# Decoder trunk with attention, gating, convolution and a mixture-of-experts feed-forward

A Trainium2 kernel in raw Bass, and a series of changes to it. Each change is traced through the code, then its result is given.

The kernel carries 256 tokens of width 1024, held as two 128-row tiles in SBUF, through mixing and feed-forward layers and then a routed mixture of experts. The sync engine streams weight tiles into a ring of 7 slots, and the scalar and vector engines split each unit of 1024 columns into a high and a low part that the tensor engine multiplies in three passes. Norm transposes, projections, attention scores and outputs, and expert products share the eight PSUM banks, which the scalar and vector engines read out. The expert part is a runtime loop over `jobs`, each of which gathers up to 128 tokens, runs 21 weight tiles and combines the previous job's output. The engines run separate instruction streams, ordered only by counting semaphores such as `gather_done`, `o_done`, `o_ready` and `zeroed`.

## The inputs

The reference program's inputs, by name, type and shape:

~~~text
x: float32 [1, 256, 1024]
norm_mix: float32 [2, 1024]
norm_ffn: float32 [2, 1024]
w_in_ab: float32 [1, 1024, 2816]
gmlp_v_gain: float32 [1, 256]
gmlp_ws: float32 [1, 4, 128, 128]
gmlp_bs: float32 [1, 4, 128]
dil_q_gain: float32 [1, 64]
dil_k_gain: float32 [1, 64]
w_out_ab: float32 [1, 512, 1024]
ffn_w_gate: float32 [1, 1024, 2816]
ffn_w_up: float32 [1, 1024, 2816]
ffn_w_down: float32 [1, 2816, 1024]
w_in_cd: float32 [1, 1024, 3072]
moba_q_gain: float32 [1, 64]
moba_k_gain: float32 [1, 64]
conv_w: float32 [1, 3, 256]
w_out_cd: float32 [1, 1024, 1024]
router_w: float32 [1, 1024, 8]
moe_w_gate: float32 [1, 8, 1024, 3584]
moe_w_up: float32 [1, 8, 1024, 3584]
moe_w_down: float32 [1, 8, 3584, 1024]
~~~

## The kernel

This version passes the check below. Parts that the changes do not touch are left out, as marked.

~~~python
from contextlib import ExitStack
import numpy as np
import concourse.bass as bass
from concourse import mybir
F32 = mybir.dt.float32
F32R = mybir.dt.float32r
BF16 = mybir.dt.bfloat16
I32 = mybir.dt.int32
ACT = mybir.ActivationFunctionType
ALU = mybir.AluOpType
AX = mybir.AxisListType
P = 128
SEQ, D = 256, 1024
TT = SEQ // P
KD = D // P
HD = 64
HH = HD // 2
GW = 256
GG = 4
HEADS = 12
QW = HEADS * HD
CW = 256
FF = 2816
FE = 3584
NE = 8
EPS = 1e-6
QSCALE = HD ** -0.5
NEG = -1e30
RING = 7
TILE = 4096
UNIT = 1024
SPLITS = 4
SLAB = 512
SLABS = FE // SLAB
JOB_TILES = 3 * SLABS
JOB_UNITS = JOB_TILES * TILE // UNIT
JOBS_MAX = NE + 3
JCOLS = JOBS_MAX + 1
C_ID, C_IOTA, C_UP, C_ONE = 0, 128, 256, 384
C_COS, C_SIN, C_LT = 512, 640, 768
C_COLS = C_LT + 64
M_DIL0, M_DIL1, M_CAUSAL = 0, 384, 1152
M_COLS = M_CAUSAL + 256
R_MIX, R_FFN, R_BS, R_CONV = 0, 16, 32, 36
R_ROWS = R_CONV + 6
B_DQ, B_DK, B_MQ, B_MK, B_GV = 0, 64, 128, 192, 256
# ... lines 47 to 110 left out
def decoder_trunk(nc, x, norm_mix, norm_ffn, w_in_ab, gmlp_v_gain, gmlp_ws, gmlp_bs, dil_q_gain, dil_k_gain,
# ... lines 112 to 115 left out
    U_MOE, T_MOE = len(units), len(tiles)
# ... lines 117 to 120 left out
    with ExitStack() as ctx:
        base = (nc.sbuf_base + 31) // 32 * 32
        place = [base]
        def at(name, shape, dt, offset):
            return nc.alloc_sbuf_tensor_at(name, [P, *shape], dt, offset=offset)
# ... lines 126 to 185 left out
        ps = ctx.enter_context(nc.psum_tensor("psum", [P, 8, 512], F32))
        ident = cst[:, C_ID:C_ID + P]
        ones = cst[:, C_ONE:C_ONE + P]
        def sem(name):
            return ctx.enter_context(nc.semaphore(name))
# ... lines 191 to 225 left out
        SS, MS, SD, RS = 0, 2, 4, 6
        HSS, HMS, HSD, HRS, HN = 16, 72, 128, 184, 56
        MX, NM, LS, RL = 240, 264, 288, 312
# ... lines 229 to 232 left out
        T_TMP, T_POS, T_OVER, T_OIDX, T_W, T_Q, T_JP, T_JG = 96, 112, 136, 144, 152, 176, 192, 216
        T_F, T_JUNK, T_CMP, T_CMP2 = 240, 248, 256, 384
        T_GTOK, T_GSLOT = 512, 514
        def bank(b, cols=512):
            return ps[:, b, 0:cols]
# ... lines 238 to 242 left out
        def part(buf, u, w):
            return buf[:, u % SPLITS, :].rearrange("p (k f) -> p k f", f=w)
        def split_hi(act, u):
            if u >= U_MOE:
                return
            t, w = units[u][0], units[u][4]
            act.wait_ge(slot_loaded[t % RING], 16 * (t // RING + 1))
            if u >= SPLITS:
                act.wait_ge(unit_used, u - SPLITS + 1)
            act.activation(part(wh, u, w), raw_unit(u), ACT.Copy).then_inc(hi_ready, 1)
# ... lines 253 to 259 left out
        def moe_raw(i, q):
            return raw[:, i % RING, q * UNIT:(q + 1) * UNIT]
# ... lines 262 to 277 left out
        ROPE_HEADS = 3
        ROPE_PARTS = TT * HEADS // ROPE_HEADS
# ... lines 280 to 319 left out
        def _(sp):
            sp.dma_start(xres[:, :, :], x[0].rearrange("(t p) d -> p t d", p=P)).then_inc(x_loaded, 16)
            sp.dma_start(cst[:, :], const_f32).then_inc(const_loaded, 16)
            sp.dma_start(par_rows[R_MIX:R_MIX + 16, :], norm_mix.rearrange("l (k p) -> (l k) p", p=P)).then_inc(par_loaded, 16)
            sp.dma_start(par_rows[R_FFN:R_FFN + 16, :], norm_ffn.rearrange("l (k p) -> (l k) p", p=P)).then_inc(par_loaded, 16)
# ... lines 325 to 337 left out
            def job_loads(e, j, static_first):
                for i, (kind, s) in enumerate(job_steps):
                    if static_first and i < RING:
                        sp.wait_ge(lo_ready, tile_last[T_MOE - RING + i] + 1)
                    else:
                        sp.wait_ge(lo_ready, j * JOB_UNITS + (U_MOE + (i - RING + 1) * (TILE // UNIT)))
                    if kind == "d":
                        src = moe_w_down[0, e, s * SLAB:(s + 1) * SLAB, :]
                        dst = raw[:, i % RING, :].rearrange("p (k f) -> p k f", k=4)
                    else:
                        w = moe_w_gate if kind == "g" else moe_w_up
                        src = w[0, e, :, s * SLAB:(s + 1) * SLAB]
                        dst = raw[:, i % RING, :].rearrange("p (k f) -> p k f", k=KD)
                    if len(src.shape) == 3:
                        src = src.rearrange("o (k p) f -> p (o k) f", p=P)
                    else:
                        src = src.rearrange("(k p) f -> p k f", p=P)
                    sp.dma_start(dst, src).then_inc(slot_loaded[i % RING], 16)
            job_loads(0, 0, True)
            with sp.Fori(1, NE - 1) as j:
                job_loads(bass.ds(j, 1), j, False)
# ... lines 359 to 367 left out
        def _(pool):
            pool.dma_start(msk[:, :], const_mask).then_inc(masks_loaded, 16)
            pool.wait_ge(ws_loaded, 16)
            pool.affine_select(out=ws_in[:, :, :], in_=ws_in[:, :, :], compare_op=ALU.is_ge, fill=0.0, base=0,
                               pattern=[[0, GG], [-1, P]], channel_multiplier=1).then_inc(ws_masked, 1)
            n = [0]
            def step(ins):
                n[0] += 1
                ins.then_inc(pool_chain, 1)
                pool.wait_ge(pool_chain, n[0])
            def rope_k(layer):
                pool.wait_ge(head_rstd, layer + 1)
                pool.wait_ge(rope_ready, layer + 1)
                for part_ in range(ROPE_PARTS):
                    rope_part(pool, step, tmp[:, 1, :], 1, part_, k_roped)
            def rope_tables(gq, gk):
                for n, g in enumerate((gq, gk)):
                    gain = rowpar[:, g:g + HD]
                    for half in range(2):
                        lo = half * HH
                        hi = HH - lo
                        last = pool.tensor_tensor(
                            rope_t[:, 2 * n + 1, :, lo:lo + HH],
                            cst[:, C_SIN:C_SIN + TT * HD].rearrange("p (t d) -> p t d", t=TT)[:, :, lo:lo + HH],
                            gain[:, hi:hi + HH].unsqueeze(1).broadcast_to([P, TT, HH]), ALU.mult)
                    last = pool.tensor_tensor(
                        rope_t[:, 2 * n, :, :],
                        cst[:, C_COS:C_COS + TT * HD].rearrange("p (t d) -> p t d", t=TT),
                        gain.unsqueeze(1).broadcast_to([P, TT, HD]), ALU.mult)
                last.then_inc(rope_ready, 1)
            pool.wait_ge(row_ready, 1)
            pool.wait_ge(const_loaded, 16)
            rope_tables(B_DQ, B_DK)
            rope_k(0)
            pool.wait_ge(q_roped, 1)
            pool.wait_ge(k_roped, 1)
            rope_tables(B_MQ, B_MK)
            rope_k(1)
            pool.wait_ge(cv_z, 1)
            pool.wait_ge(cv_copied, 2)
            conv_s = rowpar[:, B_GV:B_GV + SEQ]
            taps = [colpar[:, R_CONV + 2 * t:R_CONV + 2 * t + 2] for t in range(3)]
            for c in range(2):
                step(pool.tensor_scalar(conv_y[:, c, :], conv_z[:, c, :], taps[2][:, c:c + 1], None, ALU.mult))
            for back in (1, 2):
                for c in range(2):
                    step(pool.tensor_scalar(conv_s[:, 0:SEQ - back], conv_z[:, c, 0:SEQ - back],
                                            taps[2 - back][:, c:c + 1], None, ALU.mult))
                    step(pool.tensor_tensor(conv_y[:, c, back:SEQ], conv_y[:, c, back:SEQ],
                                            conv_s[:, 0:SEQ - back], ALU.add))
            pool.tensor_tensor(conv_y[:, :, :], conv_y[:, :, :], conv_b[:, :, :], ALU.mult).then_inc(cv_ready, 1)
            pool.wait_ge(ct_lo, 6)
            pool.memset(rt[:, T_GSLOT:T_GSLOT + 1], 0.0)
            pool.memset(rt[:, T_JP:T_JP + TT * JCOLS], -1.0)
            pool.memset(rt[:, T_JG:T_JG + TT * JCOLS], 0.0).then_inc(zeroed, 1)
            pool.memset(pick_t[:, :, :].bitcast(F32), 0.0)
            pool.wait_ge(xs_lo_ready, 1)
            for t in (y_hi[:, :], y_lo[:, :]):
                ins = pool.memset(t.bitcast(F32), 0.0)
            ins.then_inc(zeroed, 1)
        @block.tensor
        def _(pe):
            def three(out_, sh, sl, mh_, ml_, start, stop):
                pe.matmul(out_, sh, mh_, start=start, stop=False)
                pe.matmul(out_, sh, ml_, start=False, stop=False)
                return pe.matmul(out_, sl, mh_, start=False, stop=stop)
            def setup():
                pe.wait_ge(const_loaded, 16)
                pe.wait_ge(par_loaded, 64)
                pe.transpose(ps[:, 0, 0:R_ROWS], par_rows[0:R_ROWS, :], cst[0:R_ROWS, 0:R_ROWS]).then_inc(setup_pe, 1)
            def setup_rows():
                pe.wait_ge(rows_loaded, 80)
                pe.matmul(bank(3), cst[0:1, C_ONE:C_ONE + P], row_src[0:1, :], start=True, stop=True).then_inc(setup_pe, 1)
            def setup_ws():
                pe.wait_ge(ws_masked, 1)
                for g in range(GG):
                    mm = pe.transpose(ps[:, 2, g * P:(g + 1) * P], ws_in[:, g, :], ident)
                mm.then_inc(setup_pe, 1)
            def norm_T(n):
                for q in range(4):
                    pe.wait_ge(xs_act, 2 * n + q // 2 + 1)
                    pe.wait_ge(xs_dve, 2 * n + q // 2 + 1)
                    for kk in range(2):
                        for t in range(TT):
                            k = 2 * q + kk
                            mm = pe.transpose(ps[:, 4 + q, (kk * TT + t) * P:(kk * TT + t + 1) * P],
                                              xs[:, t, k * P:(k + 1) * P], ident)
                    mm.then_inc(xt_done, 1)
            def project(u0, u1, layer):
                u, c = u0, 0
                while u < u1:
                    t = units[u][0]
                    ncol = tiles[t][2]
                    b = (c % 2) * 2
                    if c == 1 and layer == 0:
                        pe.wait_ge(wsT_ready, 1)
                        pe.wait_ge(row_ready, 1)
                    if c >= 2:
                        pe.wait_ge(proj_act, read_act[layer][c - 2])
                        pe.wait_ge(proj_dve, read_dve[layer][c - 2])
                    while u < u1 and units[u][0] == t:
                        _, r0, n, _, w = units[u]
                        pe.wait_ge(lo_ready, u + 1)
                        for r in range(n):
                            k = r0 + r
                            if c == 0 and k % 2 == 0:
                                pe.wait_ge(xt_lo, 8 * layer + k // 2 + 1)
                            for tt in range(TT):
# ... lines 476 to 481 left out
            def heads_T(layer):
                pe.wait_ge(q_roped, layer + 1)
                for r in range(6):
                    if r == 3:
                        pe.wait_ge(k_roped, layer + 1)
                    if r == 4:
                        pe.wait_ge(proj_act, (6, 11)[layer])
                        pe.wait_ge(proj_dve, (5, 10)[layer])
                    which, b0 = divmod(r, 3)
                    for bb in range(2):
                        for t in range(TT):
                            blk = 2 * b0 + bb
                            c0 = which * QW + blk * P
                            mm = pe.transpose(ps[:, (4 + r) % 8, (bb * TT + t) * P:(bb * TT + t + 1) * P],
                                              pqk[:, t, c0:c0 + P], ident)
                    mm.then_inc(qkT_done, 1)
            def gmlp():
                pe.wait_ge(gv_ready, 1)
                pe.wait_ge(wsT_ready, 1)
                pe.wait_ge(qkT_dve, 3)
                pe.wait_ge(qkT_act, 3)
                for t in range(TT):
                    for g in range(GG):
                        c = (t * GG + g) * HD
                        mm = pe.matmul(ps[:, 6, c:c + HD], ws_t[:, g, :], uv[:, t, GW + g * HD:GW + (g + 1) * HD],
                                       start=True, stop=True)
                mm.then_inc(gy_done, 1)
            def attention(layer):
                items = heads_of[layer]
                o0 = 8 * layer
                for n in range(10):
                    if n < 8:
                        tt, hs = items[n]
                        keys = P * (tt + 1)
                        if n == 0:
                            pe.wait_ge(qkT_act, 3 * layer + 3)
                            pe.wait_ge(qkT_dve, 3 * layer + 3)
                        if n >= 2:
                            pe.wait_ge(max_ready, o0 + n - 1)
                        for seg, h in enumerate(hs):
                            lo = (h % 2) * HD
                            mm = pe.matmul(scores_psum(n, seg, keys), qT[lo:lo + HD, h // 2, tt * P:(tt + 1) * P],
                                           kT[lo:lo + HD, h // 2, 0:keys], start=True, stop=True)
                        mm.then_inc(s_done, 1)
                        if n == 0 and layer == 0:
                            gmlp()
                    if 1 <= n <= 8:
                        m = n - 1
                        tt, hs = items[m]
                        pe.wait_ge(p_ready, o0 + m + 1)
                        if m >= 1:
                            pe.wait_ge(pT_ready, o0 + m)
                        nb = 3 * (tt + 1)
                        for b in range(nb):
                            mm = pe.transpose(ps[:, 4 + b // 4, (b % 4) * P:(b % 4 + 1) * P],
                                              probs[:, m % 2, b * P:(b + 1) * P], ident)
                        mm.then_inc(pT_done, 1)
                    if n >= 2:
                        m = n - 2
                        tt, hs = items[m]
                        pe.wait_ge(pT_ready, o0 + m + 1)
                        if m >= 2:
                            pe.wait_ge(o_ready, o0 + m - 1)
                        if m == 1 and layer == 0:
                            pe.wait_ge(gcat_ready, 1)
                        for seg, h in enumerate(hs):
                            for kb in range(tt + 1):
                                b = seg * (tt + 1) + kb
                                if layer == 0:
                                    o = ps[:, 7 - m % 2, 0:HD]
                                    st, sp_ = b == 0, b == 3 * (tt + 1) - 1
                                else:
                                    o = ps[:, 7 - m % 2, seg * HD:(seg + 1) * HD]
                                    st, sp_ = kb == 0, kb == tt
                                mm = pe.matmul(o, probs_t[:, m % 2, b * P:(b + 1) * P],
                                               pv[:, kb, h * HD:(h + 1) * HD], start=st, stop=sp_)
                        mm.then_inc(o_done, 1)
            def cat_T(layer):
                pe.wait_ge(o_ready, 8 * (layer + 1))
                pe.wait_ge(max_ready, 8 * (layer + 1))
                for r in range(2 + layer):
                    for bb in range(2):
                        for t in range(TT):
                            blk = 2 * r + bb
                            src = cat_ab[:, t, blk * P:(blk + 1) * P] if layer == 0 else cat_c[t][:, blk * P:(blk + 1) * P]
                            mm = pe.transpose(ps[:, r, (bb * TT + t) * P:(bb * TT + t + 1) * P], src, ident)
                    mm.then_inc(ct_done, 1)
            def out_projection(layer):
                u0, u1 = (first["out_ab"], first["ffn"]) if layer == 0 else (first["out_cd"], first["moe"])
                pe.wait_ge(ct_lo, (2, 6)[layer])
                pe.wait_ge(pT_ready, 8 * (layer + 1))
                for u in range(u0, u1):
# ... lines 574 to 582 left out
            def ffn():
                u = first["ffn"]
                for s in range(len(widths) + 1):
                    if s < len(widths):
                        for bb in range(widths[s] // P):
# ... lines 588 to 590 left out
                            for which in range(2):
                                pe.wait_ge(lo_ready, u + 1)
                                o = ps[:, b % 4, which * SEQ:(which + 1) * SEQ]
                                for k in range(KD):
                                    if b == 0 and which == 0 and k % 2 == 0:
                                        pe.wait_ge(xt_lo, 4 + k // 2 + 1)
                                    mm = three(o, part(wh, u, P)[:, k, :], part(wl, u, P)[:, k, :],
# ... lines 598 to 646 left out
            for tt in range(TT):
                for k in range(KD):
                    if tt == 0 and k % 2 == 0:
                        pe.wait_ge(xt_lo, 12 + k // 2 + 1)
                    sl = slice(tt * P, tt * P + P)
# ... lines 652 to 655 left out
            sel = [rt[:, T_SEL + t * NE:T_SEL + (t + 1) * NE] for t in range(TT)]
            up = cst[:, C_UP:C_UP + P]
            pe.matmul(ps[:, 1, 0:8], up, sel[0], start=True, stop=True)
            pe.matmul(ps[:, 1, 8:16], ones, sel[0], start=True, stop=False)
            pe.matmul(ps[:, 1, 8:16], up, sel[1], start=False, stop=True)
            pe.matmul(ps[:, 1, 16:24], ones, sel[0], start=True, stop=False)
            pe.matmul(ps[:, 1, 16:24], ones, sel[1], start=False, stop=True).then_inc(cnt_done, 1)
            def gather(j1):
                pe.wait_ge(pick_ready, j1 + 1)
                for k in range(KD):
                    o = ps[:, 1 if k < 4 else 3, (k % 4) * P:(k % 4 + 1) * P]
                    for t in range(TT):
                        pe.matmul(o, xs_hi[:, t, k * P:(k + 1) * P], pick[:, t, :], start=t == 0, stop=False)
                        mm = pe.matmul(o, xs_lo[:, t, k * P:(k + 1) * P], pick[:, t, :], start=False, stop=t == TT - 1)
                    if k % 4 == 3:
                        mm.then_inc(gather_done, 1)
            def combine(j):
                pe.wait_ge(y_dve, j + 1)
                pe.wait_ge(xg_lo_ready, 2 * j + 2)
                for n, b in enumerate((5, 4, 3, 1)):
                    t, half = divmod(n, 2)
                    cs = slice(half * 512, half * 512 + 512)
                    pe.matmul(bank(b), pick_t[:, t, :], y_hi[:, cs], start=True, stop=False)
                    mm = pe.matmul(bank(b), pick_t[:, t, :], y_lo[:, cs], start=False, stop=True)
                mm.then_inc(comb_done, 1)
            def transpose_h(j, i):
                pe.wait_ge(h_ready, SLABS * j + (i + 1))
                if i >= 1:
                    pe.wait_ge(hT_lo, SLABS * j + i)
                for c in range(4):
                    mm = pe.transpose(ps[:, 4, c * P:(c + 1) * P], mh[:, i % 2, c * P:(c + 1) * P], ident)
                mm.then_inc(hT_done, 1)
            pe.wait_ge(xs_lo_ready, 1)
            gather(0)
            pe.wait_ge(zeroed, 2)
            for half in range(2):
                mm = pe.matmul(bank(6 + half), pick_t[:, 0, :], y_hi[:, 0:512], start=True, stop=True)
            mm.then_inc(y_zeroed, 1)
            pe.wait_ge(meta_ready, 1)
            jobs = pe.value_load(meta[0:1, 0:1], min_val=NE, max_val=JOBS_MAX)
            with pe.Fori(0, jobs) as j:
                for v, (kind, i) in enumerate(job_steps):
                    if kind == "g" and i == 1:
                        pe.wait_ge(comb_added, j + 1)
                    if kind == "g" and i >= 2:
                        pe.wait_ge(silu_ready, SLABS * j + (i - 1))
                    if kind == "u" and i >= 2:
                        pe.wait_ge(h_ready, SLABS * j + (i - 1))
                    if kind == "d" and i == 0:
                        pe.wait_ge(y_dve, j + 1)
                    if kind == "d":
                        pe.wait_ge(hT_lo, SLABS * j + (i + 1))
                    for q in range(4):
                        w = 4 * v + q
                        pe.wait_ge(lo_ready, j * JOB_UNITS + (U_MOE + w + 1))
                        if v == 0 and q % 2 == 0:
                            pe.wait_ge(xg_lo_ready, 2 * j + (q // 2 + 1))
                        if kind == "d":
                            for half in range(2):
                                cs = slice(half * 512, half * 512 + 512)
                                mm = three(bank(6 + half), mh_hi[:, q, :], mh_lo[:, q, :], wh[:, w % SPLITS, cs],
                                           wl[:, w % SPLITS, cs], i == 0 and q == 0, i == SLABS - 1 and q == 3)
                        else:
                            b = (0 if kind == "g" else 2) + i % 2
                            for r in range(2):
                                k = 2 * q + r
                                cs = slice(r * 512, r * 512 + 512)
                                mm = three(bank(b), xg_hi[:, k, :], xg_lo[:, k, :], wh[:, w % SPLITS, cs],
                                           wl[:, w % SPLITS, cs], k == 0, k == KD - 1)
                        mm.then_inc(unit_used, 1)
                    if kind == "g" and i == 0:
                        combine(j)
                    if kind == "g" and i >= 1:
                        transpose_h(j, i - 1)
                    if kind == "g" and i == 2:
                        for t in range(TT):
                            pe.transpose(ps[:, 5, t * P:(t + 1) * P], pick[:, t, :].bitcast(F32), ident)
                        for t in range(TT):
                            mm = pe.matmul(ps[:, 5, TT * P:TT * P + 1], pick[:, t, :].bitcast(F32),
                                           rt[:, T_GTOK + t:T_GTOK + t + 1], start=t == 0, stop=t == TT - 1)
                        mm.then_inc(pickT_done, 1)
                    if kind == "d" and i == SLABS - 2:
                        transpose_h(j, SLABS - 1)
                        gather(j + 1)
            combine(jobs)
        @block.scalar
        def _(act):
            def norm(n):
                act.preload_act_table(ACT.Sqrt)
                if n == 0:
                    act.wait_ge(x_loaded, 16)
                else:
                    act.wait_ge(res_added, n)
                act.activation(xs[:, 0, :], xres[:, 0, :], ACT.Square, accum_out=small[:, SS:SS + 1]).then_inc(sq_act, 1)
                act.wait_ge(ms_ready, n + 1)
                act.activation(small[:, SD:SD + 2], small[:, MS:MS + 2], ACT.Sqrt).then_inc(std_ready, 1)
                act.wait_ge(rstd_ready, n + 1)
                for half in range(2):
                    cs = slice(half * 512, half * 512 + 512)
                    act.activation(xs[:, 0, cs], xres[:, 0, cs], ACT.Copy, scale=small[:, RS:RS + 1]).then_inc(xs_act, 1)
                if n == 0:
                    for u in range(SPLITS):
                        split_hi(act, u)
                    act.wait_ge(col_ready, 1)
                for q in range(4):
                    act.wait_ge(xt_done, 4 * n + q + 1)
                    for kk in range(2):
                        k = 2 * q + kk
                        g = gain_rows[n] + k
                        ins = act.activation(act_hi[:, k, :], ps[:, 4 + q, kk * SEQ:(kk + 1) * SEQ], ACT.Copy,
                                             scale=colpar[:, g:g + 1])
                    ins.then_inc(xt_hi, 1)
            def project(u0, u1, layer):
                u, c = u0, 0
                while u < u1:
                    t = units[u][0]
                    ncol = tiles[t][2]
                    b = (c % 2) * 2
                    while u < u1 and units[u][0] == t:
                        split_hi(act, u + SPLITS)
                        u += 1
                    act.wait_ge(unit_used, u)
                    m = col_tiles[layer][c]
                    if m == "g":
                        act.activation(uv[:, 0, :], bank(b), ACT.Gelu_apprx_tanh)
                        act.activation(uv[:, 1, :], bank(b + 1), ACT.Gelu_apprx_tanh).then_inc(proj_act, 1)
                    else:
                        dst = pqk[:, 0, m * 512:m * 512 + ncol] if m < 3 else pv[:, 0, (m - 3) * 512:(m - 3) * 512 + ncol]
                        act.activation(dst, bank(b, ncol), ACT.Copy).then_inc(proj_act, 1)
                    if m == 2:
# ... lines 786 to 800 left out
            def attention(layer):
                o0 = 8 * layer
                for n in range(9):
                    if n < 8:
                        tt, hs = heads_of[layer][n]
                        keys = P * (tt + 1)
                        act.wait_ge(max_ready, o0 + n + 1)
                        for seg in range(3 if layer else 1):
                            w = keys if layer else 3 * keys
                            v = probs[:, n % 2, seg * w:(seg + 1) * w]
                            c = 3 * n + seg
                            ins = act.activation(v, v, ACT.Exp, bias=small[:, NM + c:NM + c + 1],
                                                 accum_out=small[:, LS + c:LS + c + 1])
                        ins.then_inc(p_ready, 1)
                    if n >= 1:
                        m = n - 1
                        nb = 3 * (heads_of[layer][m][0] + 1)
                        act.wait_ge(pT_done, o0 + m + 1)
                        if m >= 2:
                            act.wait_ge(o_done, o0 + m - 1)
                        act.activation(probs_t[:, m % 2, 0:nb * P],
                                       ps[:, 4:6, :].rearrange("p b f -> p (b f)")[:, 0:nb * P],
                                       ACT.Copy).then_inc(pT_ready, 1)
            def cat_T(layer):
                for r in range(2 + layer):
                    act.wait_ge(ct_done, 2 * layer + r + 1)
                    act.activation(act_hi[:, 2 * r:2 * r + 2, :],
                                   ps[:, r, :].rearrange("p (b f) -> p b f", b=2), ACT.Copy).then_inc(ct_hi, 1)
# ... lines 829 to 855 left out
            attention(0)
            cat_T(0)
            for u in range(first["out_ab"], first["ffn"]):
                split_hi(act, u + SPLITS)
            act.wait_ge(router_loaded, 16)
            act.activation(router_hi[:, :, :], router[:, :, :], ACT.Copy).then_inc(router_hi_ready, 1)
            norm(1)
            act.preload_act_table(ACT.Silu)
            ffn()
            norm(2)
            project(first["in_cd"], first["conv"], 1)
            for z in range(3):
                for c in range(2):
                    split_hi(act, first["conv"] + 2 * z + c + SPLITS)
                act.wait_ge(unit_used, first["conv"] + 2 * z + 2)
                if z != 1:
                    act.activation(conv_z[:, :, :] if z == 0 else conv_b[:, :, :],
                                   ps[:, 4 + z, :].rearrange("p (c f) -> p c f", c=2), ACT.Copy).then_inc(cv_copied, 1)
            heads_T(1)
            attention(1)
            cat_T(1)
            for u in range(first["out_cd"], first["moe"]):
                split_hi(act, u + SPLITS)
            norm(3)
            act.wait_ge(xs_act, 8)
            act.wait_ge(xs_dve, 8)
            act.activation(xs_hi[:, :, :], xs[:, :, :], ACT.Copy).then_inc(xs_hi_ready, 1)
            act.preload_act_table(ACT.Exp)
            act.wait_ge(diff_ready, 1)
            act.activation(rt[:, T_EXP:T_EXP + 2], rt[:, T_DIFF:T_DIFF + 2], ACT.Exp).then_inc(exp_ready, 1)
            act.preload_act_table(ACT.Silu)
            def gathered(j1):
                for k in range(KD):
                    if k % 4 == 0:
                        act.wait_ge(gather_done, 2 * j1 + (k // 4 + 1))
                    g = gain_rows[3] + k
                    ins = act.activation(xg_hi[:, k, :], ps[:, 1 if k < 4 else 3, (k % 4) * P:(k % 4 + 1) * P], ACT.Copy,
                                         scale=colpar[:, g:g + 1])
                    if k % 4 == 3:
                        ins.then_inc(xg_hi_ready, 1)
            def turned_h(j, i):
                act.wait_ge(hT_done, SLABS * j + (i + 1))
                act.activation(mh_hi[:, :, :], ps[:, 4, :].rearrange("p (c f) -> p c f", c=4), ACT.Copy).then_inc(hT_hi, 1)
            def y_out(j):
                act.wait_ge(unit_used, j * JOB_UNITS + U_MOE)
                for half in range(2):
                    act.activation(y_hi[:, half * 512:(half + 1) * 512], bank(6 + half), ACT.Copy,
                                   scale=rt[:, T_GSLOT:T_GSLOT + 1]).then_inc(y_act, 1)
            gathered(0)
            act.wait_ge(y_zeroed, 1)
            act.wait_ge(meta_ready, 1)
            jobs = act.value_load(meta[0:1, 0:1], min_val=NE, max_val=JOBS_MAX)
            with act.Fori(0, jobs) as j:
                for w in range(SPLITS):
                    moe_split_hi(act, j, w)
                y_out(j)
                for v, (kind, i) in enumerate(job_steps):
                    for w in range(4 * v + SPLITS, min(4 * v + 4 + SPLITS, JOB_UNITS)):
                        moe_split_hi(act, j, w)
                    if kind == "g":
                        act.wait_ge(unit_used, j * JOB_UNITS + (U_MOE + 4 * v + 4))
                        if i >= 2:
# ... lines 918 to 921 left out
                        if i == 2:
                            act.wait_ge(pickT_done, j + 1)
                            act.activation(pick_t[:, :, :], ps[:, 5, 0:TT * P].rearrange("p (t f) -> p t f", t=TT), ACT.Copy)
                            act.activation(rt[:, T_GSLOT:T_GSLOT + 1], ps[:, 5, TT * P:TT * P + 1],
                                           ACT.Copy).then_inc(pickT_ready, 1)
                    if kind == "d" and i == SLABS - 2:
                        turned_h(j, SLABS - 1)
                        gathered(j + 1)
            y_out(jobs)
        @block.vector
        def _(dve):
# ... lines 933 to 937 left out
            def norm(n):
                if n == 0:
                    dve.wait_ge(x_loaded, 16)
                else:
                    dve.wait_ge(res_added, n)
                link(dve.tensor_tensor_reduce(xs[:, 1, :], xres[:, 1, :], xres[:, 1, :], 1.0, 0.0, ALU.mult, ALU.add,
                                              small[:, SS + 1:SS + 2]))
                dve.wait_ge(sq_act, n + 1)
                dve.tensor_scalar(small[:, MS:MS + 2], small[:, SS:SS + 2], 1.0 / D, EPS, ALU.mult,
                                  ALU.add).then_inc(ms_ready, 1)
                dve.wait_ge(std_ready, n + 1)
                dve.reciprocal(small[:, RS:RS + 2], small[:, SD:SD + 2]).then_inc(rstd_ready, 1)
                dve.wait_ge(rstd_ready, n + 1)
                for half in range(2):
                    cs = slice(half * 512, half * 512 + 512)
                    dve.tensor_scalar(xs[:, 1, cs], xres[:, 1, cs], small[:, RS + 1:RS + 2], None,
                                      ALU.mult).then_inc(xs_dve, 1)
                if n == 0:
                    dve.wait_ge(setup_pe, 1)
                    dve.tensor_copy(colpar[:, 0:R_ROWS], ps[:, 0, 0:R_ROWS]).then_inc(col_ready, 1)
                    for u in range(SPLITS):
                        split_lo(dve, u)
                    dve.wait_ge(col_ready, 1)
                for q in range(4):
                    dve.wait_ge(xt_hi, 4 * n + q + 1)
                    for kk in range(2):
                        k = 2 * q + kk
                        g = gain_rows[n] + k
                        ins = dve.scalar_tensor_tensor(
                            out=act_lo[:, k, :], in0=ps[:, 4 + q, kk * SEQ:(kk + 1) * SEQ], scalar=colpar[:, g:g + 1],
                            in1=act_hi[:, k, :].bitcast(F32), op0=ALU.mult, op1=ALU.subtract)
                    ins.then_inc(xt_lo, 1)
                if n == 0:
                    dve.wait_ge(setup_pe, 2)
                    for c in (B_DQ, B_MQ):
                        dve.tensor_scalar(rowpar[:, c:c + HD], ps[:, 3, c:c + HD], QSCALE, None, ALU.mult)
                    dve.tensor_copy(rowpar[:, B_DK:B_DK + HD], ps[:, 3, B_DK:B_DK + HD])
                    dve.tensor_copy(rowpar[:, B_MK:512], ps[:, 3, B_MK:512]).then_inc(row_ready, 1)
# ... lines 976 to 1036 left out
            def attention(layer):
                o0 = 8 * layer
                dve.wait_ge(masks_loaded, 16)
                for n in range(10):
                    if n < 8:
                        tt, hs = heads_of[layer][n]
                        keys = P * (tt + 1)
                        dve.wait_ge(s_done, o0 + n + 1)
                        if n >= 2:
                            dve.wait_ge(pT_done, o0 + n - 1)
                        if layer == 0:
                            m0 = (M_DIL0, M_DIL1)[tt]
                            link(dve.tensor_tensor_reduce(
                                probs[:, n % 2, 0:3 * keys].rearrange("p (s k) -> p s k", s=3), scores_psum_all(n, keys),
                                msk[:, m0:m0 + 3 * keys].rearrange("p (s k) -> p s k", s=3), 1.0, NEG, ALU.add, ALU.max,
                                small[:, MX + 3 * n:MX + 3 * n + 1]))
                            dve.tensor_scalar(small[:, NM + 3 * n:NM + 3 * n + 1], small[:, MX + 3 * n:MX + 3 * n + 1],
                                              -1.0, None, ALU.mult).then_inc(max_ready, 1)
                        else:
                            m0 = M_CAUSAL + P - tt * P
                            for seg in range(3):
                                ins = dve.tensor_tensor_reduce(
                                    probs[:, n % 2, seg * keys:(seg + 1) * keys], scores_psum(n, seg, keys),
                                    msk[:, m0:m0 + keys], 1.0, NEG, ALU.add, ALU.max,
                                    small[:, MX + 3 * n + seg:MX + 3 * n + seg + 1])
                            link(ins)
                            dve.tensor_scalar(small[:, NM + 3 * n:NM + 3 * n + 3], small[:, MX + 3 * n:MX + 3 * n + 3],
                                              -1.0, None, ALU.mult).then_inc(max_ready, 1)
                    if n == 1 and layer == 0:
                        dve.wait_ge(gy_done, 1)
                        y = ps[:, 6, :].rearrange("p (t g d) -> p t g d", t=TT, g=GG)
                        for g in range(GG):
                            ins = dve.scalar_tensor_tensor(
                                out=cat_ab[:, :, g * HD:(g + 1) * HD], in0=y[:, :, g, :],
                                scalar=colpar[:, R_BS + g:R_BS + g + 1], in1=uv[:, :, g * HD:(g + 1) * HD],
                                op0=ALU.add, op1=ALU.mult)
                        ins.then_inc(gcat_ready, 1)
                    if n >= 2:
                        m = n - 2
                        tt, hs = heads_of[layer][m]
                        ns = 3 if layer else 1
                        c = 3 * m
                        dve.wait_ge(p_ready, o0 + m + 1)
                        link(dve.reciprocal(small[:, RL + c:RL + c + ns], small[:, LS + c:LS + c + ns]))
                        dve.wait_ge(o_done, o0 + m + 1)
                        if layer == 0:
                            d0 = GW + (m % 4) * HD
                            dve.tensor_scalar(cat_ab[:, tt, d0:d0 + HD], ps[:, 7 - m % 2, 0:HD], small[:, RL + c:RL + c + 1],
                                              None, ALU.mult).then_inc(o_ready, 1)
                        else:
                            d0 = (hs[0] - hs[0] % 2) * HD
                            dst = cat_c[tt][:, d0:d0 + 6 * HD].rearrange("p (s d) -> p s d", s=3)
                            dve.tensor_tensor(dst[:, :, (hs[0] % 2) * HD:(hs[0] % 2 + 1) * HD],
                                              ps[:, 7 - m % 2, 0:3 * HD].rearrange("p (s d) -> p s d", s=3),
                                              small[:, RL + c:RL + c + 3].unsqueeze(2).broadcast_to([P, 3, HD]),
                                              ALU.mult).then_inc(o_ready, 1)
            def cat_T(layer):
                for r in range(2 + layer):
                    dve.wait_ge(ct_hi, 2 * layer + r + 1)
                    dve.tensor_tensor(act_lo[:, 2 * r:2 * r + 2, :], ps[:, r, :].rearrange("p (b f) -> p b f", b=2),
                                      act_hi[:, 2 * r:2 * r + 2, :].bitcast(F32), ALU.subtract).then_inc(ct_lo, 1)
                if layer == 1:
                    dve.wait_ge(ct_hi, 6)
                    dve.tensor_tensor(act_lo[:, 6:8, :], conv_y[:, :, :], act_hi[:, 6:8, :].bitcast(F32),
                                      ALU.subtract).then_inc(ct_lo, 1)
            def residual(u_end):
                dve.wait_ge(unit_used, u_end)
# ... lines 1104 to 1159 left out
            def r(c, n=1):
                return rt[:, c:c + n]
            def r2(c):
                return rt[:, c:c + TT * NE]
            dve.wait_ge(xs_hi_ready, 1)
            dve.wait_ge(xs_act, 8)
            dve.wait_ge(xs_dve, 8)
            dve.tensor_tensor(xs_lo[:, :, :], xs[:, :, :], xs_hi[:, :, :].bitcast(F32), ALU.subtract).then_inc(xs_lo_ready, 1)
            dve.wait_ge(zeroed, 1)
            dve.wait_ge(lg_done, 1)
            link(dve.tensor_copy(r2(T_LG), ps[:, 0, 0:TT * NE]))
# ... lines 1171 to 1210 left out
            def choose(jn):
# ... lines 1212 to 1216 left out
                ins.then_inc(pick_ready, 1)
            def gathered(j1):
                for k in range(KD):
                    if k % 4 == 0:
                        dve.wait_ge(xg_hi_ready, 2 * j1 + (k // 4 + 1))
                    g = gain_rows[3] + k
                    ins = dve.scalar_tensor_tensor(
                        out=xg_lo[:, k, :], in0=ps[:, 1 if k < 4 else 3, (k % 4) * P:(k % 4 + 1) * P],
                        scalar=colpar[:, g:g + 1], in1=xg_hi[:, k, :].bitcast(F32), op0=ALU.mult, op1=ALU.subtract)
                    if k % 4 == 3:
                        ins.then_inc(xg_lo_ready, 1)
            def turned_h(j, i):
                dve.wait_ge(hT_hi, SLABS * j + (i + 1))
# ... lines 1230 to 1272 left out
            with dve.Fori(0, jobs) as j:
# ... lines 1274 to 1276 left out
                for v, (kind, i) in enumerate(job_steps):
# ... lines 1278 to 1283 left out
                    if kind == "g" and i == 2:
                        dve.wait_ge(pickT_done, j + 1)
                        dve.wait_ge(gather_done, 2 * j + 2)
                        choose(j + 1)
                    if kind == "u":
# ... lines 1289 to 1298 left out
_INS = ["x", "norm_mix", "norm_ffn", "w_in_ab", "gmlp_v_gain", "gmlp_ws", "gmlp_bs", "dil_q_gain", "dil_k_gain",
        "w_out_ab", "ffn_w_gate", "ffn_w_up", "ffn_w_down", "w_in_cd", "moba_q_gain", "moba_k_gain", "conv_w",
        "w_out_cd", "router_w", "moe_w_gate", "moe_w_up", "moe_w_down"]
def kernel(**inputs):
# ... lines 1303 to 1306 left out
    for name in _INS:
        a = np.ascontiguousarray(inputs[name])
        arrays[f"in_{name}"] = a
        args.append(nc.dram_tensor(f"in_{name}", a.shape, mybir.dt.from_np(a.dtype), kind="ExternalInput").ap())
    for name, a in zip(("const_f32", "const_mask"), constant_tables()):
        arrays[name] = a
        args.append(nc.dram_tensor(name, a.shape, mybir.dt.from_np(a.dtype), kind="ExternalInput").ap())
    args.append(nc.dram_tensor("out", (1, SEQ, D), F32, kind="ExternalOutput").ap())
# ... lines 1315 to 1318 left out
~~~

## The check

Each version is built for the chip and then run in the instruction-level simulator with its race detector on. The run must end, and the outputs must be finite and agree with the reference within bounds. A version can fail by a data race (a PSUM bank conflict among them), a semaphore race, a deadlock, NaN or inf, wrong values, a read of memory that it has not written, or a refusal by the build. The simulator fills memory that was never written with NaN and refuses most reads of bytes that still belong to an earlier tile.

## Change 1, to the kernel above

~~~diff
--- before.py
+++ after.py
@@ -877,17 +877,16 @@
             for u in range(first["out_cd"], first["moe"]):
                 split_hi(act, u + SPLITS)
             norm(3)
+            act.preload_act_table(ACT.Exp)
             act.wait_ge(xs_act, 8)
             act.wait_ge(xs_dve, 8)
             act.activation(xs_hi[:, :, :], xs[:, :, :], ACT.Copy).then_inc(xs_hi_ready, 1)
-            act.preload_act_table(ACT.Exp)
             act.wait_ge(diff_ready, 1)
             act.activation(rt[:, T_EXP:T_EXP + 2], rt[:, T_DIFF:T_DIFF + 2], ACT.Exp).then_inc(exp_ready, 1)
             act.preload_act_table(ACT.Silu)
             def gathered(j1):
+                act.wait_ge(gather_done, j1 + 1)
                 for k in range(KD):
-                    if k % 4 == 0:
-                        act.wait_ge(gather_done, 2 * j1 + (k // 4 + 1))
                     g = gain_rows[3] + k
                     ins = act.activation(xg_hi[:, k, :], ps[:, 1 if k < 4 else 3, (k % 4) * P:(k % 4 + 1) * P], ACT.Copy,
                                          scale=colpar[:, g:g + 1])
~~~

The change issues the `ACT.Exp` table preload ahead of the copy into `xs_hi`, and replaces the two `gather_done` waits inside `gathered` on the scalar engine with one wait for `j1 + 1`. Two things are to be checked: whether the Exp table is the active one when `T_EXP` is computed, and whether banks 1 and 3 both hold the finished gather of `j1` before `gathered` reads them.

`act.preload_act_table(ACT.Exp)` now follows `norm(3)` directly. From there to the `T_EXP` activation the scalar queue holds only waits and one `ACT.Copy` into `xs_hi`; the Silu preload comes after. The Trainium skill, "ScalarE: Activation LUTs", lists copy among the functions that every table set carries, so the copy forces no switch and Exp is active for `T_EXP`.

On the tensor engine, `gather` runs `mm.then_inc(gather_done, 1)` at `k` 3 and at `k` 7, two counts per gather. Slices 0 to 3 go to bank 1 and slices 4 to 7 to bank 3. For `gathered(0)` the new wait is `gather_done` at 1, which the last matmul of slice 3 meets. Sixteen matmuls into bank 3 are still to come.

The scalar engine reads bank 1 four times and then, at `k` 4, reads `ps[:, 3, 0:128]` with no further wait, so the tensor engine's writes of bank 3 are unordered against it. `gathered(1)` is weaker still, since its count of 2 is already met by the first gather, but `gathered(0)` runs before the loop.

Verdict: it fails with a data race.

Result: the version failed with a data race.

~~~text
PsumBankConflict: PSUM bank conflict (core 0): Activation READ(psum) and the earlier PE WRITE(psum) both use PSUM bank 3, partitions 0-31, and nothing orders them: the earlier instruction is PE instruction #2550 and engine Activation is only synchronized with PE instructions through #2543. Two engines may not access one 2048-byte PSUM bank within the same 32-partition quadrant at the same time, reads included and whether or not their bytes overlap (here partitions 0-127 on PE and 0-127 on Activation): the bank is one single-ported RAM per partition and the hardware does not arbitrate. On trn2 the NEFF runs to completion and NRT reports TRAINIUM_NC_ERROR_TYPE_PSUM_COLLISION (NRT_EXEC_COMPLETED_WITH_ERR, code 1004), a colliding read can return corrupted data and a colliding Activation or DVE write is mostly dropped; measured for every pairing of a PE write, an Activation read or write and a DVE read or write in one block, clean across quadrants and across banks. Order the two with a semaphore wait, or put them on different banks. (neuron-cc's scheduler fences such pairs, in a pass concourse does not run; Tile serializes the accesses to each PSUM bank.)
[cut]
~~~

## Change 2, to the kernel above

~~~diff
--- before.py
+++ after.py
@@ -506,10 +506,14 @@
                         mm = pe.matmul(ps[:, 6, c:c + HD], ws_t[:, g, :], uv[:, t, GW + g * HD:GW + (g + 1) * HD],
                                        start=True, stop=True)
                 mm.then_inc(gy_done, 1)
+            def fill(n=1):
+                for _ in range(n):
+                    pe.matmul(ps[:, 7, 256:512], ident, cst[:, 0:256], start=True, stop=True)
             def attention(layer):
                 items = heads_of[layer]
                 o0 = 8 * layer
                 for n in range(10):
+                    fill(4 if n==1 else 0 if n==0 else 0)
                     if n < 8:
                         tt, hs = items[n]
                         keys = P * (tt + 1)
@@ -525,6 +529,7 @@
                         mm.then_inc(s_done, 1)
                         if n == 0 and layer == 0:
                             gmlp()
+                    fill(4 if n==0 else 2)
                     if 1 <= n <= 8:
                         m = n - 1
                         tt, hs = items[m]
~~~

The change adds `fill`, whose matmuls write columns 256 to 511 of PSUM bank 7, and calls it in `attention` before the scores at `n == 1` and after the score block in every iteration. Two things are to be checked: whether what `heads_T` left in bank 7 has been read before the first `fill`, and whether each `fill` is ordered against the vector engine's reads of attention outputs in bank 7.

`heads_T` puts round `r` into bank `(4 + r) % 8`, so round 3 uses bank 7. At `n == 0` the upper call is `fill(0)`. The tensor engine then waits for `qkT_act` and `qkT_dve` at `3 * layer + 3`, three counts each for the six rounds, before the scores. The first real `fill` stands after those waits, so this place is closed.

Attention outputs go to `ps[:, 7 - m % 2, ...]`, so `m` 0 lies in bank 7. The tensor engine writes it at `n == 2` and signals `o_done` 1. At `n == 3` its only wait before the lower `fill(2)` is `max_ready` at 2, which the vector engine signals in its own pass `n == 1`.

The vector engine reads `ps[:, 7 - m % 2, 0:HD]` for `m` 0 in pass `n == 2`, after `max_ready` 3 and after `o_done` 1. No wait on `o_ready` precedes that `fill`. Columns 256 to 511 are disjoint from 0 to 63, but the Trainium skill, "PSUM — Partial Sum Buffer", makes any two engines in one bank and quadrant collide, so the two accesses conflict.

Verdict: it fails with a data race.

Result: the version failed with a data race.

~~~text
PsumBankConflict: PSUM bank conflict (core 0): DVE READ(psum) and the earlier PE WRITE(psum) both use PSUM bank 7, partitions 0-31, and nothing orders them: the earlier instruction is PE instruction #377 and engine DVE is only synchronized with PE instructions through #372. Two engines may not access one 2048-byte PSUM bank within the same 32-partition quadrant at the same time, reads included and whether or not their bytes overlap (here partitions 0-127 on PE and 0-127 on DVE): the bank is one single-ported RAM per partition and the hardware does not arbitrate. On trn2 the NEFF runs to completion and NRT reports TRAINIUM_NC_ERROR_TYPE_PSUM_COLLISION (NRT_EXEC_COMPLETED_WITH_ERR, code 1004), a colliding read can return corrupted data and a colliding Activation or DVE write is mostly dropped; measured for every pairing of a PE write, an Activation read or write and a DVE read or write in one block, clean across quadrants and across banks. Order the two with a semaphore wait, or put them on different banks. (neuron-cc's scheduler fences such pairs, in a pass concourse does not run; Tile serializes the accesses to each PSUM bank.)
[cut]
~~~

## Change 3, to the kernel above

~~~diff
--- before.py
+++ after.py
@@ -685,12 +685,12 @@
                 for c in range(4):
                     mm = pe.transpose(ps[:, 4, c * P:(c + 1) * P], mh[:, i % 2, c * P:(c + 1) * P], ident)
                 mm.then_inc(hT_done, 1)
-            pe.wait_ge(xs_lo_ready, 1)
-            gather(0)
-            pe.wait_ge(zeroed, 2)
+            pe.wait_ge(zeroed, 1)
             for half in range(2):
                 mm = pe.matmul(bank(6 + half), pick_t[:, 0, :], y_hi[:, 0:512], start=True, stop=True)
             mm.then_inc(y_zeroed, 1)
+            pe.wait_ge(xs_lo_ready, 1)
+            gather(0)
             pe.wait_ge(meta_ready, 1)
             jobs = pe.value_load(meta[0:1, 0:1], min_val=NE, max_val=JOBS_MAX)
             with pe.Fori(0, jobs) as j:
~~~

The change moves the two matmuls that signal `y_zeroed` ahead of `gather(0)` and its `xs_lo_ready` wait, and has them wait for `zeroed` at 1 instead of 2. Two things are to be checked: whether banks 6 and 7 have been read by `norm(3)` before these matmuls write them, and whether the memsets of `pick_t` and `y_hi` are complete before these matmuls read them.

`norm_T` writes banks 4 to 7, one per `q`. For `norm(3)` the scalar engine reads each bank and signals `xt_hi`; the vector engine waits for that, reads the bank and signals `xt_lo`, counts 13 to 16. Earlier on its queue the tensor engine waits for `xt_lo` at `12 + k // 2 + 1`, which is 15 at `k` 4 and 16 at `k` 6. Banks 6 and 7 have therefore been read by both engines before the moved matmuls write them.

On the pool engine, `zeroed` reaches 1 on the memset of `T_JG`. Behind it come the memset of `pick_t`, then `pool.wait_ge(xs_lo_ready, 1)`, then the memsets of `y_hi` and `y_lo`. Only the last of these increments `zeroed`, to 2, and no other pool increment follows `T_JG`.

The first moved matmul streams `y_hi[:, 0:512]` after `zeroed` at 1, so nothing orders it behind the memset of `y_hi`. The same instruction takes `pick_t`, whose memset is also past the signal; `y_hi` is further behind, beyond one more wait. The matmul can read `y_hi` before it is cleared.

Verdict: it fails with a data race.

Result: the version failed with a data race.

~~~text
RaceCondition: Single-core race (core 0)
READ(moe_y_hi_95) without proper synchronization with prior op WRITE(moe_y_hi_95) which is Pool instruction #115, but this READ is only synchronized with Pool instructions through #113.
Prior Instruction I-722 :  PL Memset wait:S[xs_lo_ready]>=1 out=[dt.float32@moe_y_hi_95_set:[[1024, 128], [1, 1024]]] mode=Const constant=0 
Current Instruction I-3585 :  PE Matmult wait:S[zeroed]>=1 out=[dt.float32@psum_set+3072:[[4096, 128], [1, 512]]] in=[dt.float32r@moe_y_hi_95_set:[[1024, 128], [1, 512]], dt.float32r@pick_T_99_set:[[256, 128], [1, 128]]] start_tensor_calc=True stop_tensor_calc=True tile_size=(128, 128) tile_position=(0, 0) 
~~~
